# A change to a kernel

A Trainium2 kernel in raw Bass. Each change is traced through the code before it is run; then its result is given, and at the end why.

## The inputs

From the reference program:

~~~python
D_MODEL = 1024
BATCH = 1
SEQ = 512
DEPTH = 1
DEC_BATCH = 8
DEC_SEQ = 4
PAST_LEN = 4096
PAGE_SIZE = 128
H_RET = 4
DK_RET = D_MODEL // H_RET
DV_RET = 2 * DK_RET
D_RET_QK = H_RET * DK_RET
D_RET_V = H_RET * DV_RET
RET_CHUNK = 128
ROPE_BASE = 10000.0
GN_EPS = 1e-5
D_RNN = 1536
RNN_BLOCK = 128
N_RNN_BLOCKS = D_RNN // RNN_BLOCK
CONV_W = 4
LRU_C = 8.0
D_FF = -(-8 * D_MODEL // (3 * 256)) * 256
RMS_EPS = 1e-6
IN_WIDTHS = (D_RET_QK, D_RET_QK, D_RET_V, D_RET_V, D_RNN, D_RNN)
N_IN = sum(IN_WIDTHS)
SPLITS = tuple(int(s) for s in np.cumsum(IN_WIDTHS)[:-1])
kernel_name = "retnet_rglru_parallel_gated_decoder_step"
~~~

The reference program's inputs, by name, type and shape:

~~~text
x_prompt: float32 [1, 512, 1024]
x_sample: float32 [8, 4, 1024]
state_ret: float32 [1, 8, 4, 256, 512]
state_rnn_h: float32 [1, 8, 1536]
state_rnn_conv: float32 [1, 8, 3, 1536]
c_prompt: float32 [1, 1024]
c_sample: float32 [8, 1024]
w_ada: float32 [1, 1024, 6144]
b_ada: float32 [1, 6144]
norm_pre_mix: float32 [1, 1024]
norm_post_mix: float32 [1, 1024]
norm_pre_ffn: float32 [1, 1024]
norm_post_ffn: float32 [1, 1024]
w_in: float32 [1, 1024, 9216]
ret_gn_w: float32 [1, 2048]
w_br_ret: float32 [1, 2048, 1024]
conv_w: float32 [1, 4, 1536]
conv_b: float32 [1, 1536]
w_rg_a: float32 [1, 12, 128, 128]
b_rg_a: float32 [1, 1536]
w_rg_x: float32 [1, 12, 128, 128]
b_rg_x: float32 [1, 1536]
lru_param: float32 [1, 1536]
w_br_rnn: float32 [1, 1536, 1024]
w_mgate: float32 [1, 1024, 2048]
b_mgate: float32 [1, 2048]
w_out: float32 [1, 1024, 1024]
w_ffn_in: float32 [1, 1024, 5632]
w_ffn_out: float32 [1, 2816, 1024]
~~~

## The kernel

This version passes the check below. Parts that the changes do not touch are left out, as marked.

~~~python
from contextlib import ExitStack
import math
import numpy as np
import concourse.bass as bass
from concourse import mybir
ALU = mybir.AluOpType
ACT = mybir.ActivationFunctionType
F32 = mybir.dt.float32
F32R = mybir.dt.float32r
P = 128
D = 1024
KD = D // P
SEQ = 512
# ... lines 14 to 16 left out
T = SEQ + NS
HALF = T // 2
NSEQ = 1 + NB
PAST = 4096
H = 4
DK = 256
DV = 512
# ... lines 24 to 27 left out
JT = SEQ // P
ET = DV // P
# ... lines 30 to 40 left out
CON = {}
# ... lines 42 to 73 left out
        self.bank = {}
# ... lines 75 to 98 left out
        for side, key in enumerate(keys):
# ... lines 100 to 106 left out
        self.bank[key] = (b, self.uses[b])
# ... lines 108 to 111 left out
LAST_PARTS = (slice(0, 352), slice(352, T))
# ... lines 113 to 120 left out
BLOCK = KD // 2 * P
def retention_units(h):
    after = {("v", 0): [], ("v", 1): ["tv0"], ("v", 2): ["tv1"], ("v", 3): ["tv2"], ("k", 0): ["tv3", "tvs"],
             ("q", 0): ["tk"]}
    if h:
        after[("v", 0)].append("mean")
        after[("v", 2)].append("var")
        after.update({("br", 1): ["p0"], ("br", 3): ["sc", "b0"], ("br", 5): ["b1", "p1"], ("br", 7): ["o01", "b2"],
                      ("g", 0): ["b3", "o23", "p2"], ("g", 1): ["fs", "b4"], ("g", 2): ["b5", "p3"],
                      ("g", 3): ["b6", "os", "b7"]})
    else:
        after.update({("g", 0): ["p0", "sc", "b0"], ("g", 1): ["o01", "b1", "p1", "o2", "b2"],
# ... lines 133 to 135 left out
def head_tiles(h):
    tiles = [("v", e) for e in range(ET)] + [("k", 0), ("k", 1), ("q", 0), ("q", 1)]
    if h:
        tiles += [("br", m) for m in range(KD)]
    return tiles + [("g", e) for e in range(ET)]
# ... lines 141 to 155 left out
def make_plan():
    pl = Plan()
    ring = [0]
    def bank(key):
# ... lines 160 to 164 left out
    def br_tile(h, m):
        if m % 2 == 0:
            pl.add_slab(("br", h, m // 2, "w"), ET * 2 * P)
        pl.add_tile(("br", h, m))
        pl.step(("br", h, m // 2, "w"), ("br", h, m))
    def mean(h):
        for half in range(2):
            bank(("mu", h, half))
    def var(h):
        for half in range(2):
            bank(("ss", h, half))
    def unit(h, name):
        if name == "tk":
            bank(("tk", h, 0))
            bank(("tk", h, 1))
            bank(("tks", h))
        elif name == "var":
            var(h - 1)
        elif name[0] == "t":
            bank(("tvs", h) if name == "tvs" else ("tv", h, int(name[2])))
        elif name == "sc":
            for j in range(JT):
                bank(("sc", h, j))
            bank(("scs", h))
        elif name[0] == "o" and name != "os":
            for c in name[1:]:
                bank(("o", h, int(c)))
        elif name == "fs":
            for d in range(2):
                bank(("fs", h, d))
        elif name[0] == "b":
            for d in range(2):
                bank(("sn", h, int(name[1]), d))
        elif name == "os":
            bank(("os", h))
        elif name == "mean":
# ... lines 201 to 211 left out
    for m in range(KD):
        pl.add_tile(("bn", m))
        for i, n in enumerate(BN_PARTS):
# ... lines 215 to 220 left out
        after = retention_units(h)
# ... lines 222 to 248 left out
    for name, m, half in held:
        pl.step((name, m, "w", 0), (name, m, half))
    for key in (("post", 0), ("pre2", 0), ("post", 1), ("pre2", 1)):
        bank(key)
    for half in range(2):
# ... lines 254 to 260 left out
    pl.banks_before = list(pl.uses)
# ... lines 262 to 265 left out
    for i, n in enumerate(FO_PARTS):
# ... lines 267 to 270 left out
    for half in range(2):
        bank(("post2", half))
    return pl
def slab_source(w, key):
# ... lines 275 to 291 left out
    off = sum(FO_PARTS[:key[3]]) * P
    return w["w_fo"][key[1], :, off:off + FO_PARTS[key[3]] * P]
def hybrid_layer_kernel(nc, w, out):
    pl = make_plan()
    def val(table, key):
        at, n = table[key]
        return slice(at, at + n)
    with ExitStack() as top:
        def sem(name):
            return top.enter_context(nc.semaphore(name))
        def sb(ctx, name, shape, dt=F32):
            return ctx.enter_context(nc.sbuf_tensor(name, shape, dt))
        ps = top.enter_context(nc.psum_tensor("ps", [P, 8, 512], F32))
        h_scope = ExitStack()
        h_mem = sb(h_scope, "h_mem", [P, 2, KD, T])
        h_scope.close()
# ... lines 308 to 324 left out
        start = ExitStack()
# ... lines 326 to 332 left out
        start.close()
        gbr_scope = ExitStack()
        gbr = sb(gbr_scope, "gbr", [P, KD, T])
        rnn = ExitStack()
# ... lines 337 to 342 left out
        rec = ExitStack()
# ... lines 344 to 354 left out
        h0a = sb(rec, "h0a", [P, NB])
        rec.close()
        ada_more = sb(rnn, "ada_more", [P, ADA_RING - ADA_EARLY, COLS])
        rnn.close()
        ret = ExitStack()
        acc = sb(ret, "acc", [P, KD, T])
# ... lines 361 to 378 stand in the diff
        os_tok = rot[:, 0, 0:DV]
        dec = sb(ret, "dec", [P, SEQ])
        cosin = sb(ret, "cosin", [P, 2, T])
        state = sb(ret, "state", [P, STATES, 2, DV])
        turning = ExitStack()
        v3 = sb(turning, "v3", [P, ET, 3 * NS])
        k3 = sb(turning, "k3", [P, 2, 3 * NS])
        turning.close()
        f_out = pm[:, 0:2 * DV].rearrange("p (d e) -> p d e", d=2)
        ret.close()
        gbr_scope.close()
        ffn = ExitStack()
        norm = ExitStack()
# ... lines 392 to 395 left out
        norm.close()
# ... lines 397 to 400 left out
        early = ExitStack()
# ... lines 402 to 407 left out
        early.close()
        a_scope = ExitStack()
        a_mem = sb(a_scope, "a_mem", [P, 2, NF, T])
        a_scope.close()
# ... lines 412 to 416 left out
        ffn.close()
# ... lines 418 to 435 left out
        dve_step, act_step, pool_step = sem("dve_step"), sem("act_step"), sem("pool_step")
# ... lines 437 to 447 left out
        eps_ready, z_ready, c4_ready = sem("eps_ready"), sem("z_ready"), sem("c4_ready")
        hist_ready, tails_saved = sem("hist_ready"), sem("tails_saved")
        xc_ready, u_ready, e_ready, su_ready = sem("xc_ready"), sem("u_ready"), sem("e_ready"), sem("su_ready")
        ix_ready = sem("ix_ready")
        scanned, last_saved, y_ready = sem("scanned"), sem("last_saved"), sem("y_ready")
        q_ready, k_ready, qc_ready = sem("q_ready"), sem("k_ready"), sem("qc_ready")
# ... lines 454 to 459 stand in the diff
        s1_in = [sem(f"s1_in{i}") for i in range(2)]
        s3_in = [sem(f"s3_in{i}") for i in range(2)]
        s1_added = [sem(f"s1_added{i}") for i in range(2)]
        s3_added = [sem(f"s3_added{i}") for i in range(2)]
        a22_in = sem("a22_in")
        y_normed, y_added = sem("y_normed"), sem("y_added")
# ... lines 466 to 473 left out
        def ccol(name, i=0, n=None, rows=P):
            a, k = CON[name]
            n = k if n is None else n
            return con[0:rows, a + i:a + i + n]
        def halves(ap):
            return ap.rearrange("p (a c) -> p a c", a=2)
        def out_tile(key):
            p = pl.tile[key] % 2
            return ps[:, 2 * p:2 * p + 2, 0:HALF]
        def out_part(part):
            n = LAST_PARTS[part].stop - LAST_PARTS[part].start
            return ps[:, 2 * (pl.tile[("fo", KD - 1)] % 2) + part, 0:n]
        def out_half(key):
            pair, side = pl.half_tile[key]
            return ps[:, 2 * (pl.tile[pair] % 2) + side, 0:HALF]
# ... lines 489 to 505 left out
        def block_columns(w, h, name, k):
            if name == "A22":
                at = HALF + k % 2 * P
                return h[:, k // 2, at:at + P]
            slab, side = {"A11": (0, 0), "A12": (0, 1), "S1": (1, 0), "S3": (1, 1), "S2": (2, 0), "S4": (2, 1)}[name]
            at = side * BLOCK + k * P
            return w[:, place_of(slab), at:at + P]
# ... lines 513 to 527 left out
        def cols_of(half):
            return slice(half * HALF, (half + 1) * HALF)
        def prompt_of(half):
            return slice(half * HALF, HALF if half == 0 else SEQ)
# ... lines 532 to 545 left out
        def wait_full(eng, key):
            b, u = pl.bank[key]
            eng.wait_ge(bank_full[b], u + 1)
        def freed(key):
            b, u = pl.bank[key]
            return bank_free[b], u + 1
        def wait_freed(eng, key):
            eng.wait_ge(*freed(key))
# ... lines 554 to 567 left out
            return work[:, (4, 5, 0, 1)[k], :]
        def raw_slab(i):
            kind, n = pl.place[i]
            if kind == "early":
                return early_raw0[:, n, :] if n < 4 else early_raw1[:, n - 4, :], early_in[n], 16, None
            return raw[:, n % RAW, :], raw_in[n % RAW], 16 * (n // RAW + 1), pl.kinds[kind][n - RAW] if n >= RAW else None
# ... lines 574 to 582 stand in the diff
            eng.wait_ge(stored, 16)
            wait_pair(eng, ("adt", ADA_BLOCKS - 1))
        class Own:
            def __init__(self, eng, step):
                self.eng, self.step, self.count = eng, step, {}
            def done(self, ins, signal=None, value=None, wait=True):
# ... lines 589 to 596 left out
        def _(sp):
# ... lines 598 to 648 left out
            for h in range(H):
                load_to(pl.slab[("k", h, 0, "w", 0)])
                if h:
                    wait_freed(sp, ("sc", h - 1, JT - 1))
# ... lines 653 to 689 left out
            for i, ks in enumerate(LAST_TILES):
# ... lines 691 to 694 left out
        def _(pe):
# ... lines 696 to 699 left out
            def three_passes(dst, s, wcol, x_hi, x_lo, first, last):
                hi, lo, _ = parts_of(s)
                whi, wlo = hi[:, wcol:wcol + P], lo[:, wcol:wcol + P]
                for j, (a, b) in enumerate(((whi, x_hi), (whi, x_lo), (wlo, x_hi))):
# ... lines 704 to 707 left out
            def part_passes(dst, s, wcol, x_hi, x_lo, cols, first, last):
                hi, lo, _ = parts_of(s)
                whi, wlo = hi[:, wcol:wcol + P], lo[:, wcol:wcol + P]
                for j, (a, b) in enumerate(((whi, x_hi), (whi, x_lo), (wlo, x_hi))):
                    mm = nc.tensor.matmul(dst, a, b[:, cols], start=first and j == 0, stop=last and j == 2)
                return mm
            def project(key, parts, hi, lo, ready=None, base=0, after=None, before_last=None, each=None):
# ... lines 715 to 717 left out
                k, total = 0, sum(parts)
                for i, n in enumerate(parts):
# ... lines 720 to 734 left out
            def take_bank(key):
                b, u = pl.bank[key]
                if u:
                    pe.wait_ge(bank_free[b], u)
                return ps[:, b, :], bank_full[b]
            def take_pair(key):
# ... lines 741 to 743 left out
                return ps[:, 2 * p:2 * p + 2, :], pair_full[p]
            def modulation(bank, k, slab, last):
                for g in range(GROUPS):
                    mm = nc.tensor.matmul(ps[g * ROWS:(g + 1) * ROWS, bank, 0:ADA_COLS], c_rows[:, k, :],
                                          slab[:, g * ADA_COLS:(g + 1) * ADA_COLS], start=k == 0, stop=k == KD - 1,
                                          skip_group_check=True)
                mm.then_inc(last, 1)
            def ada_turn(rows, dst, signal):
                for j in range(ADA_COLS // P):
                    mm = nc.tensor.transpose(dst[:, j * P:(j + 1) * P], rows[:, j * P:(j + 1) * P], ccol("ident"))
                mm.then_inc(signal, 1)
            def add_squares(half, ks):
                if ks[0] == 0:
                    take_bank(("pre2", half))
                dst, full = ps[:, pl.bank[("pre2", half)][0], :], bank_full[pl.bank[("pre2", half)][0]]
                for k in ks:
                    pe.wait_ge(xsq_ready, KD * half + k + 1)
                    mm = nc.tensor.matmul(dst[:, 0:HALF], ccol("ones"), x1_sq[:, k, :], start=k == 0, stop=k == KD - 1)
                if k == KD - 1:
                    mm.then_inc(full, 1)
            def total_part(key, cols, value):
                pe.wait_ge(norm_summed, value)
                dst, full = take_bank(key)
                nc.tensor.matmul(dst[:, 0:cols.stop - cols.start], ccol("ones"), rsn[:, cols], start=True,
                                 stop=True).then_inc(full, 1)
            pe.wait_ge(con_in, 16)
            for k in range(KD):
                pe.wait_ge(sq_ready, k + 1)
                for half in range(2):
                    mm = nc.tensor.matmul(ps[:, 6 + half, 0:HALF], ccol("ones"),
# ... lines 774 to 777 left out
            def turn_first(b):
                pe.wait_ge(row_ready, b + 1)
                ada_turn(ada_row0[:, b, :], ps[:, 4 + b, :], turned0)
# ... lines 781 to 808 left out
            def recurrent_gates(n):
# ... lines 810 to 812 left out
                for g, name in enumerate(("r", "i")):
# ... lines 814 to 832 left out
            for m in range(KD):
                def modulate(part, m=m):
                    for j, (b, k) in enumerate(later_slabs(m, part)):
# ... lines 836 to 845 left out
            def branch(h, m):
                if m == 0:
                    pe.wait_ge(r_ready, ET * (h + 1))
# ... lines 849 to 852 left out
                for k in range(ET):
                    mm = three_passes(out_tile(key), s, (k * 2 + m % 2) * P, r_hi[:, k, :],
                                      r_lo[:, k, :], k == 0, k == ET - 1)
                mm.then_inc(multiplied, 1)
            def total(keys, src, ready, value):
                pe.wait_ge(ready, value)
                for half, key in enumerate(keys):
                    dst, full = take_bank(key)
                    nc.tensor.matmul(dst[:, 0:HALF], ccol("ones"), src[:, half * HALF:(half + 1) * HALF],
# ... lines 862 to 866 left out
            def turn_v(h, e):
                wait_took(pe, ("v", h, e))
                dst, full = take_bank(("tv", h, e))
                for j in range(JT):
                    mm = nc.tensor.transpose(dst[:, j * P:(j + 1) * P], vf[:, e % 2, j * P:(j + 1) * P], ccol("ident"))
                mm.then_inc(full, 1)
            def turn_samples(key, src, n):
                dst, full = take_bank(key)
                for d in range(n):
                    mm = nc.tensor.transpose(dst[0:3 * NS, d * P:(d + 1) * P], src[:, d, :], ccol("ident"))
                mm.then_inc(full, 1)
            def turn_k(h):
                pe.wait_ge(k_ready, h + 1)
                for half in range(2):
                    dst, full = take_bank(("tk", h, half))
                    for j in range(2):
                        for d in range(2):
                            mm = nc.tensor.transpose(dst[:, j * DK + d * P:j * DK + (d + 1) * P],
                                                     k_r[:, d, (2 * half + j) * P:(2 * half + j + 1) * P],
                                                     ccol("ident"))
# ... lines 887 to 889 left out
            def score(h):
                pe.wait_ge(q_ready, h + 1)
                for j in range(JT):
                    dst, full = take_bank(("sc", h, j))
                    for d in range(2):
                        mm = nc.tensor.matmul(dst[:, 0:SEQ - j * P], k_r[:, d, j * P:(j + 1) * P],
                                              q_r[:, d, j * P:SEQ], start=d == 0, stop=d == 1)
                    mm.then_inc(full, 1)
                dst, full = take_bank(("scs", h))
                for d in range(2):
                    mm = nc.tensor.matmul(dst[0:NS, 0:NS], k_r[:, d, SEQ:T], q_r[:, d, SEQ:T],
# ... lines 901 to 916 stand in the diff
                    wait_freed(pe, ("tk", h, half))
# ... lines 918 to 925 stand in the diff
                    if h:
                        wait_freed(pe, ("os7", h - 1))
                    pe.wait_ge(qc_ready, h + 1)
                for b in (2 * pair, 2 * pair + 1):
                    u = h * NB + b
                    pe.wait_ge(s_loaded[u % STATES], 16 * (u // STATES + 1))
                for b in (2 * pair, 2 * pair + 1):
                    u = h * NB + b
                    for d in range(2):
                        g = 2 * (b % 2) + d
                        nc.tensor.matmul(ps[g * NS:(g + 1) * NS, 7, :], q_st[:, d, NS * b:NS * (b + 1)],
                                         state[:, u % STATES, d, :], start=pair == 0, stop=pair == NB // 2 - 1 and g > 0,
                                         skip_group_check=True)
# ... lines 939 to 950 left out
            def within_samples(h):
                wait_freed(pe, ("scs", h))
                wait_freed(pe, ("tvs", h))
                nc.tensor.matmul(ps[0:NS, 7, :], pms[:, :], v_raw[0:NS, :], start=False, stop=True,
                                 skip_group_check=True).then_inc(bank_full[7], 1)
            def turn_outputs(h):
                wait_freed(pe, ("os7", h))
                dst, full = take_bank(("os", h))
                for e in range(ET):
                    mm = nc.tensor.transpose(dst[:, e * P:(e + 1) * P], os_tok[:, e * P:(e + 1) * P], ccol("ident"))
                mm.then_inc(full, 1)
            def unit(h, name):
                if name == "tk":
                    turn_k(h)
                elif name == "var":
                    var_sums(h - 1)
                elif name == "tvs":
                    pe.wait_ge(v3_ready, ET * (h + 1))
                    turn_samples(("tvs", h), v3, ET)
                elif name[0] == "t":
                    turn_v(h, int(name[2]))
                elif name == "sc":
                    score(h)
                elif name[0] == "o" and name != "os":
                    outputs(h, [int(c) for c in name[1:]])
                elif name == "fs":
                    final_state(h)
                elif name[0] == "p":
                    cross(h, int(name[1]))
                elif name[0] == "b":
                    sample(h, int(name[1]))
                elif name == "os":
                    turn_outputs(h)
                elif name == "mean":
# ... lines 985 to 1012 left out
            for i, key in enumerate(held_halves()):
# ... lines 1014 to 1040 left out
            def product(bank, block, name, add=False):
                for k in range(KD // 2):
                    whi, wlo = (block_columns(w, h, block, k) for w, h in ((w_hi, h_hi), (w_lo, h_lo)))
                    xh, xl = x_block(h_hi, x_hi, name)[:, k, :], x_block(h_lo, x_lo, name)[:, k, :]
                    for j, (a, b) in enumerate(((whi, xh), (whi, xl), (wlo, xh))):
                        mm = nc.tensor.matmul(ps[:, bank, 0:HALF], a, b, start=not add and k == 0 and j == 0,
                                              stop=k == KD // 2 - 1 and j == 2, skip_group_check=True)
# ... lines 1048 to 1084 left out
            for half in range(2):
                k = 0
                for i, n in enumerate(FO_PARTS):
# ... lines 1088 to 1101 left out
            nc.tensor.matmul(dst, ccol("ones"), rsn[:, cols], start=True, stop=False)
            pe.wait_ge(sq_ready, SQUARES)
            nc.tensor.matmul(dst, ccol("ones"), sqn[:, (KD - 1) % 2, cols], start=False, stop=True).then_inc(full, 1)
        @block.scalar
        def _(act):
# ... lines 1107 to 1110 left out
            def split_to(s):
                while nxt[0] <= s and nxt[0] < len(pl.slabs):
# ... lines 1113 to 1121 left out
                    A(hi[:, 0:cols], src[:, 0:cols], ACT.Copy).then_inc(hi_ready, 1)
# ... lines 1123 to 1125 left out
            def evacuate(key, dst, func=ACT.Copy, **kw):
                wait_tile(act, key)
                do(A(halves(dst), out_tile(key), func, **kw), *took(key), wait=False)
            def hi_of_first(part):
                act.wait_ge(samples_ready, part + 1)
                for k in range(part * KD // 2, (part + 1) * KD // 2):
                    if k % 2:
                        x = x_in[:, k, 0:SEQ]
                        do(A(x, x, ACT.Identity, scale=scale1[:, k, 0:1], bias=mod[:, k, 0:1]))
                    else:
                        act.wait_ge(modulated, k // 2 + 1)
                    do(A(h_hi[:, k, :], x_in[:, k, :], ACT.Copy), h_hi_ready, wait=False)
            def std(key, half, dst, n, eps, cols=None):
                wait_full(act, (*key, half))
                b = pl.bank[(*key, half)][0]
                cols = cols_of(half) if cols is None else cols
                do(A(dst[:, cols], ps[:, b, 0:cols.stop - cols.start], ACT.Sqrt, bias=eps[:, 0:1], scale=1.0 / n),
                   *freed((*key, half)), wait=False)
# ... lines 1144 to 1152 left out
            do(A(tiny[:, 1, 0:NR], tiny[:, 0, 0:NR], ACT.Exp, scale=-1.0), lru_e, wait=False)
# ... lines 1154 to 1157 left out
            do(A(halves(rs_in[:]), ps[:, 6:8, 0:HALF], ACT.Sqrt, bias=eps_rms[:, 0:1], scale=1.0 / D), std_ready,
               wait=False)
            for b in range(FIRST_BLOCKS):
                act.wait_ge(block_done, KD * (b + 1))
                do(A(ada_row0[:, b, :], ps[:, (2, 7)[b], 0:ADA_COLS], ACT.Copy), row_ready, wait=False)
                split_to(pl.slab[(("xr", "gr")[b], 0, "w", 0)])
                hi_of_first(b)
            def gates(n):
# ... lines 1166 to 1172 left out
                do(A(halves(rr[:, n % 2, :]), ps[:, 4:6, 0:HALF], ACT.Sigmoid, bias=vcol("b_a", n)),
                   *pair_freed(("r", n)))
                wait_pair(act, ("i", n))
                do(A(halves(i), ps[:, 6:8, 0:HALF], ACT.Sigmoid, bias=vcol("b_x", n)), *pair_freed(("i", n)),
                   wait=False)
                do(A(u, rr[:, n % 2, :], ACT.Tanh, scale=c4[:, n:n + 1]), u_ready)
            def roots(tiles):
                for n in tiles:
                    do(A(ee[:, n % 2, :], rr[:, n % 2, :], ACT.Exp, scale=c2n[:, n:n + 1]), e_ready, wait=False)
                for n in tiles:
                    do(A(su[:, n % 2, :], uu[:, n % 2, :], ACT.Sqrt), su_ready, wait=False)
            def modulation_rows(b):
# ... lines 1185 to 1187 left out
                do(A(ada_row[:, :], ps[:, 4, 0:ADA_COLS], ACT.Copy), *pair_freed(("ad", b)), wait=False)
            act.wait_ge(h_ready, KD)
            for n in range(NR):
# ... lines 1191 to 1198 left out
                do(A(halves(xc[:, n % 2, :]), t, ACT.Identity, scale=vcol("conv_w", 4 * n + 3), bias=vcol("conv_b", n)),
                   wait=False)
                do(A(xp[:, n % 2, 3:3 + HALF], t[:, 0, :], ACT.Copy), wait=False)
                do(A(xp[:, n % 2, 3 + HALF:3 + SEQ], t[:, 1, 0:SEQ - HALF], ACT.Copy), wait=False)
                do(A(xs[:, n % 2, :, 3:3 + TS], t[:, 1, SEQ - HALF:HALF].rearrange("p (b t) -> p b t", t=TS),
                     ACT.Copy), *took(("xr", n)), wait=False)
# ... lines 1205 to 1222 left out
            def gn_squares(h):
# ... lines 1224 to 1227 left out
                for k in range(ET):
                    do(A(square_of(k), oo[:, k, :], ACT.Square), o_squared, wait=False)
            def turned(key, dst, src, **kw):
                wait_full(act, key)
                do(A(dst, src, ACT.Copy, **kw), *freed(key), wait=False)
            def spare(key):
                return ps[:, pl.bank[key][0], :]
            def evacuate_head(name, h, i):
                key = (name, h, i)
                if name == "v":
                    if i >= 2 or h:
                        wait_full(act, ("tv", h, i - 2) if i >= 2 else ("tv", h - 1, i + 2))
                        act.wait_ge(v3_ready, ET * h + i - 1)
                    evacuate(key, vf[:, i % 2, :])
                elif name == "g":
                    if h:
                        act.wait_ge(r_ready, ET * h)
                    evacuate(key, gs[:, i, :], ACT.Silu)
            def unit(h, name):
                if name == "var":
                    for half in range(2):
                        std(("ss", h - 1), half, rs_gn, DV, eps_gn)
                elif name == "tvs":
                    if h:
                        act.wait_ge(vst_ready, h)
                    turned(("tvs", h), v_raw[:, :], spare(("tvs", h))[0:3 * NS, :])
                elif name == "tk":
                    if h:
                        wait_full(act, ("fs", h - 1, 1))
# ... lines 1257 to 1273 stand in the diff
                    for o in (int(c) for c in name[1:]):
                        turned(("o", h, o), oo[:, o, 0:SEQ], spare(("o", h, o)))
                elif name == "fs":
                    for d in range(2):
                        if h:
                            act.wait_ge(f_stored[d], 16 * h)
                        turned(("fs", h, d), f_out[:, d, :], spare(("fs", h, d)))
                        wait_freed(act, ("fs", h, d))
                        act.dma_start(out["rp"][h, d * P:(d + 1) * P, :], f_out[:, d, :]).then_inc(f_stored[d], 16)
                elif name == "p3":
                    turned(("os7", h), os_tok, ps[:, 7, :])
                elif name == "mean":
# ... lines 1286 to 1298 left out
            for m in range(KD):
                ahead(("ga", m))
                if m == 0:
                    act.wait_ge(v3_ready, ET * H)
                    act.wait_ge(k3_ready, H)
                if m == 6:
                    act.wait_ge(r_ready, ET * H)
# ... lines 1306 to 1310 left out
            for m in range(KD):
                split_to(pl.slab[("br", H - 1, m // 2, "w")] + AHEAD)
                act.wait_ge(mixed, m + 1)
                do(A(h_hi[:, m, :], acc[:, m, :], ACT.Copy), mix_hi_ready, wait=False)
            def gated(name, m, gate, added):
# ... lines 1316 to 1320 left out
                do(A(mo[:, m, 0:HALF], t[:, 0, :], ACT.Copy, scale=gate[:, m, 0:1]), wait=False)
                do(A(mo[:, m, HALF:SEQ], t[:, 1, 0:SEQ - HALF], ACT.Copy, scale=gate[:, m, 0:1]), wait=False)
                do(A(mo[:, m, SEQ:T], t[:, 1, SEQ - HALF:HALF], ACT.Copy), *took((name, m)), wait=False)
            def gated_half(name, m, half, t, gate, added, read):
# ... lines 1325 to 1327 left out
                if half == 0:
                    do(A(mo[:, m, 0:HALF], t, ACT.Copy, scale=gate[:, m, 0:1]), *read, wait=False)
                    return
                do(A(mo[:, m, HALF:SEQ], t[:, 0:SEQ - HALF], ACT.Copy, scale=gate[:, m, 0:1]), wait=False)
                do(A(mo[:, m, SEQ:T], t[:, SEQ - HALF:HALF], ACT.Copy), *read, wait=False)
# ... lines 1333 to 1346 left out
            def keep(half):
                at = prompt_of(half)
                for k in range(KD):
                    act.wait_ge(h_ready, KD * (1 + half) + k + 1)
                    do(A(mo[:, k, at], mo[:, k, at], ACT.Identity, bias=mod[:, 3 * KD + k, 0:1]), h_kept, wait=False)
# ... lines 1352 to 1386 left out
            def hi_of_sum(i):
                act.wait_ge(x_summed, i + 1)
                name = ("XC", "XB", "XA", "XD")[i]
                do(A(x_block(None, x_hi, name), x_block(None, mo, name), ACT.Copy), x_hi_ready, wait=False)
# ... lines 1391 to 1400 left out
            def hi_of_blocks(p, slab):
# ... lines 1402 to 1407 left out
                elif slab == 1:
                    act.wait_ge(s1_added[u], loaded)
                    act.wait_ge(s3_added[u], loaded)
                elif slab == 2:
# ... lines 1412 to 1416 left out
                elif slab < 3:
# ... lines 1418 to 1420 left out
                do(A(blocks_to(w_hi, h_hi, slab), blocks_from(p, slab), ACT.Copy), blocks_hi, wait=False)
            def copy_part(p, i, product):
# ... lines 1423 to 1426 left out
                do(A(copied(i), ps[:, t if i == 1 else q, 0:HALF], ACT.Copy), part_copied, wait=False)
# ... lines 1428 to 1430 left out
            def hi_of_gated(p):
                act.wait_ge(pair_gated, p + 1)
                do(A(a_hi[:, FIRST + p, :], a_tmp[:, 0, :], ACT.Copy), a_hi_ready, wait=False)
# ... lines 1434 to 1465 left out
            for part, cols in enumerate(LAST_PARTS):
# ... lines 1467 to 1470 left out
                do(A(mo[:, last, cols.start:end], t[:, 0:end - cols.start], ACT.Copy, scale=gate2[:, last, 0:1]),
                   *((None, None) if part else (mo_ready, 2)), wait=False)
                if part:
                    do(A(mo[:, last, SEQ:T], t[:, SEQ - cols.start:T - cols.start], ACT.Copy), *took(("fo", last)),
# ... lines 1475 to 1477 left out
        def _(dve):
# ... lines 1479 to 1482 left out
            def split_to(s):
                while nxt[0] <= s and nxt[0] < len(pl.slabs):
# ... lines 1485 to 1488 left out
                    V.tensor_tensor(lo[:, 0:cols], raw_slab(i)[0][:, 0:cols], hi[:, 0:cols].bitcast(F32),
                                    ALU.subtract).then_inc(lo_ready, 1)
# ... lines 1491 to 1493 left out
            def split_x(hi, lo, x, signal):
                do(V.tensor_copy(hi, x))
                do(V.tensor_tensor(lo, x, hi.bitcast(F32), ALU.subtract), signal)
# ... lines 1497 to 1500 left out
            def lo_of_input(first, x, k):
                dve.wait_ge(h_hi_ready, first + k + 1)
                do(V.tensor_tensor(h_lo[:, k, :], x, h_hi[:, k, :].bitcast(F32), ALU.subtract), h_ready)
# ... lines 1504 to 1528 left out
            def first_input(part):
                ks = slice(part * KD // 2, (part + 1) * KD // 2)
                dve.wait_ge(turned0, part + 1)
                for n in (0, 1):
                    do(add_bias(KD * n + ks.start, ps[:, 4 + part, :], 2 * n, 2))
# ... lines 1534 to 1585 left out
            def ada_out(b):
                wait_pair(dve, ("adt", b))
                do(add_bias(KD * b, ps[:, 6, :], 0, GROUPS), *pair_freed(("adt", b)))
# ... lines 1589 to 1617 left out
            def rope(name, h, i):
# ... lines 1619 to 1625 left out
                else:
                    do(V.tensor_tensor(halves(rot[:, 0, :]), x, sin, ALU.mult), wait=False)
                    do(V.tensor_tensor(halves(rot[:, 1, :]), x, cos, ALU.mult), *took((name, h, 1)))
                    do(V.tensor_tensor(dst[:, 0, :], dst[:, 0, :], rot[:, 0, :], ALU.subtract), wait=False)
                    do(V.tensor_tensor(dst[:, 1, :], dst[:, 1, :], rot[:, 1, :], ALU.add), signal)
            def spread_queries(h):
                cross = ccol("cross", h * NS, NS).unsqueeze(1).to_broadcast([P, 2, NS])
# ... lines 1633 to 1637 left out
            def centre(h):
                for half in range(2):
# ... lines 1640 to 1642 left out
                    mu = ps[:, pl.bank[key][0], 0:HALF].unsqueeze(1).to_broadcast([P, ET, HALF])
                    do(V.scalar_tensor_tensor(x, mu, -1.0 / DV, x, ALU.mult, ALU.add), *freed(key))
            def add_tiles(h):
                wait_full(dve, ("os", h))
                parts = ps[:, pl.bank[("os", h)][0], :].rearrange("p (e g c) -> p e c g", e=ET, c=NS)
                do(V.tensor_reduce(oo[:, :, SEQ:T], parts, mybir.AxisListType.X, ALU.add), *freed(("os", h)))
                for e in range(ET):
# ... lines 1650 to 1652 left out
            def add_squares(h):
                dve.wait_ge(o_squared, ET * (h + 1))
                do(V.tensor_tensor(rot, rot, q_r, ALU.add))
                do(V.tensor_tensor(rot[:, 0, :], rot[:, 0, :], rot[:, 1, :], ALU.add), sq_summed)
            def normalise(h, part):
# ... lines 1658 to 1663 left out
                for e in ((0,), (1, 2), (3,))[part]:
                    x = oo[:, e, :]
                    do(V.scalar_tensor_tensor(x, x, vcol("gn", ET * h + e), rs_gn, ALU.mult, ALU.mult))
                    do(V.tensor_tensor(x, x, gs[:, e, :], ALU.mult))
                    split_x(r_hi[:, e, :], r_lo[:, e, :], x, r_ready)
# ... lines 1669 to 1687 left out
            def lo_of_mix(m):
                dve.wait_ge(mix_hi_ready, m + 1)
                do(V.tensor_tensor(h_lo[:, m, :], acc[:, m, :], h_hi[:, m, :].bitcast(F32), ALU.subtract), mix_ready)
            def decay_scores(h):
                dve.wait_ge(dec_in, 16 * (h + 1))
                if h:
                    wait_full(dve, ("o", h - 1, ET - 1))
                    for d in range(2):
                        dve.wait_ge(f_stored[d], 16 * h)
# ... lines 1697 to 1708 stand in the diff
                do(V.tensor_tensor(v_st[NS:2 * NS, :], v_raw[NS:2 * NS, :], v_st[NS:2 * NS, :].bitcast(F32),
                                   ALU.subtract), vst_ready)
            def update_state(h, b):
                u = h * NB + b
                for d in range(2):
                    key = ("sn", h, b, d)
                    wait_full(dve, key)
                    do(V.scalar_tensor_tensor(state[:, u % STATES, d, :], state[:, u % STATES, d, :], gamma(h) ** TS,
                                              ps[:, pl.bank[key][0], :], ALU.mult, ALU.add), *freed(key),
# ... lines 1718 to 1725 left out
            for h in range(H):
                after = retention_units(h)
                for name, i in head_tiles(h):
# ... lines 1729 to 1736 left out
                        rope(name, h, i)
                    if (name, i) == ("q", 1):
                        if h:
                            wait_full(dve, ("os7", h - 1))
                        spread_queries(h)
                        split_sample_values(h)
# ... lines 1743 to 1748 stand in the diff
                            add_tiles(h)
                        elif u == "mean":
                            centre(h - 1)
                    if h and (name, i) == ("v", 1):
                        add_squares(h - 1)
                    if h and (name, i) in NORMALISE_AFTER:
# ... lines 1755 to 1776 left out
            whole = slice(0, T)
# ... lines 1778 to 1794 left out
            def second_input(half, between=None):
                at = prompt_of(half)
                for k in range(KD + 1):
                    if k < KD:
                        do(V.scalar_tensor_tensor(mo[:, k, at], xr_[:, k, at], scale2[:, k, 0:1], rsn[:, at], ALU.mult,
# ... lines 1800 to 1802 left out
                    if k:
                        dve.wait_ge(h_hi_ready, KD * (1 + half) + k)
                        do(V.scalar_tensor_tensor(h_lo[:, k - 1, at], mo[:, k - 1, at], mod[:, 3 * KD + k - 1, 0:1],
                                                  h_hi[:, k - 1, at].bitcast(F32), ALU.add, ALU.subtract), h_ready)
# ... lines 1807 to 1842 left out
            def samples_of_second():
# ... lines 1844 to 1846 left out
                do(V.tensor_tensor(h_lo[:, :, SEQ:T], hs2, h_hi[:, :, SEQ:T].bitcast(F32), ALU.subtract))
# ... lines 1848 to 1851 left out
            def sums_of_input():
# ... lines 1853 to 1855 left out
                do(V.tensor_tensor(b11, b11, b12, ALU.subtract), x_summed)
                do(V.tensor_tensor(b12, b22, b12, ALU.subtract), x_summed)
                do(V.scalar_tensor_tensor(b22, b11, -1.0, b22, ALU.mult, ALU.subtract), x_summed)
                do(V.scalar_tensor_tensor(b21, b22, -1.0, b21, ALU.mult, ALU.subtract), x_summed)
            def lo_of_sum(i):
                name = ("XC", "XB", "XA", "XD")[i]
                dve.wait_ge(x_hi_ready, i + 1)
                do(V.tensor_tensor(x_block(None, x_lo, name), x_block(None, mo, name),
                                   x_block(None, x_hi, name).bitcast(F32), ALU.subtract), x_ready)
# ... lines 1865 to 1872 left out
            def lo_of_blocks(p, slab):
# ... lines 1874 to 1877 left out
                do(V.tensor_tensor(blocks_to(w_lo, h_lo, slab), blocks_from(p, slab),
                                   blocks_to(w_hi, h_hi, slab).bitcast(F32), ALU.subtract), blocks_ready)
            gate, up = a_tmp[:, 0, :], a_tmp[:, 1, :]
            def first_row(p, half):
# ... lines 1882 to 1884 left out
                do(V.tensor_tensor(gate[:, cols_of(half)], copied((0, 2)[half]), ps[:, (s, t)[half], 0:HALF], ALU.add),
# ... lines 1886 to 1889 left out
            def gated_pair(p):
                dve.wait_ge(half_gated, 2 * EARLY + p + 1)
                dve.wait_ge(product_done, products_until(p, 7))
                for half in range(2):
                    g = gate[:, cols_of(half)]
                    u = up[:, cols_of(1)] if half else ps[:, product_banks(p)[0], 0:HALF]
                    do(V.scalar_tensor_tensor(g, u, -1.0, g, ALU.mult, ALU.mult), pair_gated if half else banks_read)
            def lo_of_gated(p):
                dve.wait_ge(a_hi_ready, p + 1)
                do(V.tensor_tensor(a_lo[:, FIRST + p, :], gate, a_hi[:, FIRST + p, :].bitcast(F32), ALU.subtract), a_ready)
# ... lines 1900 to 1953 left out
            def add_last(ks):
                at = LAST_PARTS[1]
                y, x = mo[:, ks, at], xr_[:, ks, at]
                r = rsn[:, at].unsqueeze(1).to_broadcast([P, ks.stop - ks.start, at.stop - at.start])
# ... lines 1958 to 1975 left out
        def _(pool):
# ... lines 1977 to 2031 left out
            for h in range(H):
                for e in range(ET):
                    wait_took(pool, ("v", h, e))
                    if h and e == 0:
                        wait_full(pool, ("tvs", h - 1))
# ... lines 2037 to 2077 left out
def constants():
    con = np.zeros((P, NCON), np.float32)
    def put(name, rows, a):
        at, n = CON[name]
# ... lines 2082 to 2102 left out
    kk, mm = w.shape
    return w.reshape(kk // P, P, mm // P, P).transpose(2, 1, 0, 3).reshape(mm // P, P, kk)
def kernel(**inputs):
# ... lines 2106 to 2108 left out
    at = {}
# ... lines 2110 to 2148 left out
    arrays, ins, dst = {}, {}, {}
# ... lines 2150 to 2153 left out
    for name, shape in outs.items():
        dst[name] = nc.dram_tensor(f"out_{name}", shape, F32, kind="ExternalOutput").ap()
# ... lines 2156 to 2164 left out
~~~

## The check

Each version is built for the chip and then run in the instruction-level simulator with its race detector on. The run must end, and the outputs must be finite and agree with the reference within bounds. A version can fail by a data race, a semaphore race, a deadlock, NaN or inf, wrong values, a read of memory that it has not written, or a refusal by the build. The simulator fills memory that was never written with NaN and refuses most reads of bytes that still belong to an earlier tile.

## Change 1, to the kernel above

~~~diff
--- before.py
+++ after.py
@@ -361,18 +361,26 @@
         work = sb(ret, "work", [P, 8, T])
         q_r, k_r, rot, vf = work[:, 0:2, :], work[:, 2:4, :], work[:, 4:6, :], work[:, 6:8, :]
         rs_gn = rot[:, 0, :]
-        r_hi = sb(ret, "r_hi", [P, ET, T], F32R)
-        r_lo = sb(ret, "r_lo", [P, ET, T], F32R)
+        r_scope = ExitStack()
+        r_hi = sb(r_scope, "r_hi", [P, ET, T], F32R)
+        r_lo = sb(r_scope, "r_lo", [P, ET, T], F32R)
+        r_scope.close()
         gs = sb(ret, "gs", [P, ET, T])
         oo = sb(ret, "oo", [P, ET, T])
-        v_tok = sb(ret, "v_tok", [P, JT, DV])
-        k_tok = sb(ret, "k_tok", [P, JT, DK])
+        v_hi = sb(ret, "v_hi", [P, JT, DV], F32R)
+        v_lo = sb(ret, "v_lo", [P, JT, DV], F32R)
+        k_hi = sb(ret, "k_hi", [P, JT, DK], F32R)
+        k_lo = sb(ret, "k_lo", [P, JT, DK], F32R)
         v_raw = sb(ret, "v_raw", [3 * NS, DV])
         v_st = sb(ret, "v_st", [3 * NS, DV], F32R)
         k_raw = sb(ret, "k_raw", [3 * NS, DK])
         k_msk = sb(ret, "k_msk", [3 * NS, DK])
         k_st = sb(ret, "k_st", [3 * NS, 2, DK], F32R)
+        pm_scope = ExitStack()
+        pm_lo = sb(pm_scope, "pm_lo", [P, sum(SEQ - j * P for j in range(JT))], F32R)
+        pm_scope.close()
         pm = sb(ret, "pm", [P, sum(SEQ - j * P for j in range(JT))])
+        pm_hi = sb(ret, "pm_hi", [P, sum(SEQ - j * P for j in range(JT))], F32R)
         pms = sb(ret, "pms", [NS, NS])
         q_st = sb(ret, "q_st", [P, 2, NB * (NS + TS)])
         q_x = sb(ret, "q_x", [P, 2, NS])
@@ -454,6 +462,8 @@
         k3_ready, v3_ready = sem("k3_ready"), sem("v3_ready")
         vst_ready, kst_ready = sem("vst_ready"), sem("kst_ready")
         r_ready = sem("r_ready")
+        v_hi_ready, k_hi_ready, pm_hi_ready, pm_ready = (sem(n) for n in ("v_hi_ready", "k_hi_ready", "pm_hi_ready",
+                                                                          "pm_ready"))
         mixed, mix_hi_ready, mix_ready, x1_ready = (sem(n) for n in ("mixed", "mix_hi_ready", "mix_ready", "x1_ready"))
         a_ready, y_done = sem("a_ready"), sem("y_done")
         a11_in = [sem(f"a11_in{i}") for i in range(2)]
@@ -574,9 +584,9 @@
         def late_slab(n):
             i = n % ADA_RING
             return ada_late[:, i, :] if i < ADA_EARLY else ada_more[:, i - ADA_EARLY, :]
-        def scores(j):
+        def scores(table, j):
             at = sum(SEQ - i * P for i in range(j))
-            return pm[:, at:at + SEQ - j * P]
+            return table[:, at:at + SEQ - j * P]
         def rnn_memory_free(eng):
             for m in (KD - 2, KD - 1):
                 wait_took(eng, ("bn", m))
@@ -901,16 +911,16 @@
                                           start=d == 0, stop=d == 1)
                 mm.then_inc(full, 1)
             def outputs(h, tiles):
-                for j in range(JT):
-                    wait_freed(pe, ("sc", h, j))
+                pe.wait_ge(pm_ready, JT * (h + 1))
                 for o in range(ET):
                     wait_freed(pe, ("tv", h, o))
                 for o in tiles:
                     dst, full = take_bank(("o", h, o))
                     for j in range(JT):
-                        mm = nc.tensor.matmul(dst[:, j * P:SEQ], v_tok[:, j, o * P:(o + 1) * P],
-                                              scores(j), start=j == 0, stop=j == JT - 1,
-                                              skip_group_check=True)
+                        for i, (v, s) in enumerate(((v_hi, pm_hi), (v_hi, pm_lo), (v_lo, pm_hi))):
+                            mm = nc.tensor.matmul(dst[:, j * P:SEQ], v[:, j, o * P:(o + 1) * P], scores(s, j),
+                                                  start=j == 0 and i == 0, stop=j == JT - 1 and i == 2,
+                                                  skip_group_check=True)
                     mm.then_inc(full, 1)
             def final_state(h):
                 for half in range(2):
@@ -918,8 +928,9 @@
                 for d in range(2):
                     dst, full = take_bank(("fs", h, d))
                     for j in range(JT):
-                        mm = nc.tensor.matmul(dst[:, :], k_tok[:, j, d * P:(d + 1) * P], v_tok[:, j, :],
-                                              start=j == 0, stop=j == JT - 1)
+                        for i, (k, v) in enumerate(((k_hi, v_hi), (k_hi, v_lo), (k_lo, v_hi))):
+                            mm = nc.tensor.matmul(dst[:, :], k[:, j, d * P:(d + 1) * P], v[:, j, :],
+                                                  start=j == 0 and i == 0, stop=j == JT - 1 and i == 2)
                     mm.then_inc(full, 1)
             def cross(h, pair):
                 if pair == 0:
@@ -1257,17 +1268,22 @@
                         act.wait_ge(kst_ready, NB * h)
                     for half in range(2):
                         wait_full(act, ("tk", h, half))
-                        do(A(k_tok[:, 2 * half, :], spare(("tk", h, half))[:, 0:DK], ACT.Copy,
-                             scale=ccol("kdec", 2 * half * H + h, 1)), wait=False)
-                        turned(("tk", h, half), k_tok[:, 2 * half + 1, :], spare(("tk", h, half))[:, DK:2 * DK],
-                               scale=ccol("kdec", (2 * half + 1) * H + h, 1))
+                        for j in (2 * half, 2 * half + 1):
+                            at = j % 2 * DK
+                            do(A(k_hi[:, j, :], spare(("tk", h, half))[:, at:at + DK], ACT.Copy,
+                                 scale=ccol("kdec", j * H + h, 1)), k_hi_ready, wait=False)
                     turned(("tks", h), k_raw[:, :], spare(("tks", h))[0:3 * NS, 0:DK])
                 elif name[0] == "t":
                     e = int(name[2])
                     if h and e == 0:
                         wait_full(act, ("fs", h - 1, 1))
-                    turned(("tv", h, e), v_tok[:, :, e * P:(e + 1) * P],
-                           spare(("tv", h, e)).rearrange("p (j c) -> p j c", j=JT))
+                    wait_full(act, ("tv", h, e))
+                    do(A(v_hi[:, :, e * P:(e + 1) * P], spare(("tv", h, e)).rearrange("p (j c) -> p j c", j=JT), ACT.Copy),
+                       v_hi_ready, wait=False)
+                elif name == "sc":
+                    for j in range(JT):
+                        wait_freed(act, ("sc", h, j))
+                        do(A(scores(pm_hi, j), scores(pm, j), ACT.Copy), pm_hi_ready, wait=False)
                 elif name[0] == "o" and name != "os":
                     if h:
                         act.wait_ge(r_ready, ET * h)
@@ -1697,12 +1713,28 @@
                 for j in range(JT):
                     key = ("sc", h, j)
                     wait_full(dve, key)
-                    do(V.tensor_tensor(scores(j), ps[:, pl.bank[key][0], 0:SEQ - j * P],
+                    do(V.tensor_tensor(scores(pm, j), ps[:, pl.bank[key][0], 0:SEQ - j * P],
                                        dec[:, 0:SEQ - j * P], ALU.mult), *freed(key), wait=False)
                 key = ("scs", h)
                 wait_full(dve, key)
                 do(V.tensor_tensor(pms[:, :], ps[0:NS, pl.bank[key][0], 0:NS],
                                    ccol("sdec", h * NS, NS, NS), ALU.mult), *freed(key), wait=False)
+                for j in range(JT):
+                    dve.wait_ge(pm_hi_ready, JT * h + j + 1)
+                    do(V.tensor_tensor(scores(pm_lo, j), scores(pm, j), scores(pm_hi, j).bitcast(F32), ALU.subtract),
+                       pm_ready, wait=False)
+            def lo_of_values(h, e):
+                key, at = ("tv", h, e), slice(e * P, (e + 1) * P)
+                dve.wait_ge(v_hi_ready, ET * h + e + 1)
+                do(V.tensor_tensor(v_lo[:, :, at], ps[:, pl.bank[key][0], :].rearrange("p (j c) -> p j c", j=JT),
+                                   v_hi[:, :, at].bitcast(F32), ALU.subtract), *freed(key), wait=False)
+            def lo_of_keys(h):
+                for j in range(JT):
+                    key, at = ("tk", h, j // 2), j % 2 * DK
+                    dve.wait_ge(k_hi_ready, JT * h + 2 * (j // 2) + 2)
+                    do(V.scalar_tensor_tensor(k_lo[:, j, :], ps[:, pl.bank[key][0], at:at + DK],
+                                              ccol("kdec", j * H + h, 1), k_hi[:, j, :].bitcast(F32), ALU.mult,
+                                              ALU.subtract), *(freed(key) if j % 2 else (None, None)), wait=False)
             def split_sample_values(h):
                 wait_freed(dve, ("tvs", h))
                 do(V.tensor_copy(v_st[:, :], v_raw[:, :]))
@@ -1743,6 +1775,10 @@
                     for u in after.get((name, i), ()):
                         if u == "sc":
                             decay_scores(h)
+                        elif u == "tk":
+                            lo_of_keys(h)
+                        elif u[0] == "t" and u != "tvs":
+                            lo_of_values(h, int(u[2]))
                         elif u[0] == "b":
                             update_state(h, int(u[1]))
                         elif u == "os":
~~~

### Trace

1. The hunks, in order.
- Allocation: `r_hi`/`r_lo` go in `r_scope`, closed before `gs` and `oo`. `v_tok`/`k_tok` become `v_hi, v_lo, k_hi, k_lo` in F32R. `pm_lo` goes in `pm_scope`, closed before `pm`. `pm_hi` is new.
- Four semaphores are added: `v_hi_ready, k_hi_ready, pm_hi_ready, pm_ready`.
- `scores` takes a table.
- PE: `outputs` and `final_state` use three F32R passes. `outputs` waits on `pm_ready`, no longer on the `sc` frees.
- ACT: it writes `k_hi`, `v_hi`, `pm_hi` and no longer frees `tk` and `tv`.
- DVE: `pm_lo`, `lo_of_values` and `lo_of_keys` are new; DVE now frees `tv` and `tk`.
- DVE dispatch gains `tk` and `tv`.

2. Space. NS = 8*4 = 32, so T = 544 and a [P, 4, 544] fp32 tile takes 8704 bytes per partition. Closing `r_scope` gives back 17408. Added: `v_lo` 4*512*4 = 8192, `k_lo` 4*256*4 = 4096, `pm_hi` (512+384+256+128)*4 = 5120. The sum is 17408, so the end of `ret` does not move. `pm_lo` costs nothing. No growth.

3. Aliases. `gs` lands exactly on `r_hi` and `oo` exactly on `r_lo`, since shapes and order match. Does `normalise` destroy its own inputs? For each e it multiplies `x = oo[:, e, :]` by `gs[:, e, :]`, then `split_x` copies x to `r_hi[:, e, :]` (over `gs[e]`, already consumed) and writes `r_lo[:, e, :] = x - hi` over x. Each element is read and written at the same address by one instruction. Each `do` has the default wait, so the copy is complete before the subtract. Values survive.

4. Can ACT overwrite `r_hi` through `gs` while PE reads it? Head h=1 has tiles v, k, q, br0..br7, then g. `evacuate_head("g")` waits for `r_ready >= 4h` and, through `wait_tile`, for the g tile's matmuls. PE computes g0 after br7, and the Trainium skill's TensorE page says matmuls start and complete in program order. All `branch` reads of `r_hi` precede g0's completion.

5. The same question for `oo` over `r_lo`. For h > 0 the first output unit is `("br", 7): ["o01", "b2"]`. ACT's copy into `oo[:, o, 0:SEQ]` waits for the bank of `("o", h, o)` to be full, and those matmuls follow the last branch tile. `add_tiles` writes `oo[:, :, SEQ:T]` only after `("os", h)`, attached to g3. For h = 0 no branch has run. For h = 3 the final branches come in the tail, with no later head to write `gs` or `oo`. Ordered.

6. Keys. ACT on half 0 writes j = 0, 1, each raising `k_hi_ready`; half 1 does j = 2, 3. DVE waits for `JT*h + 2*(j//2) + 2`: at h=0, 2, 2, 4, 4; at h=3, 14, 14, 16, 16. Thus both ACT reads of a bank are complete before DVE reads it, which excludes an ACT/DVE bank collision. The columns `at` are 0, 256 on both engines. The free comes on odd j, after the even j op in DVE's FIFO. `final_state` therefore sees both `k_lo` pieces. Each vector instruction has one PSUM tensor; `kdec` is a [P,1] scalar and `k_hi` is in SBUF, all legal.

7. Values. DVE waits for `4h + e + 1`, from the one ACT increment per e. Free is now after `v_lo`. `outputs` waits for all four `tv` frees, so hi and lo are both present. `final_state` follows on PE. Overwrite at h+1: ACT at e == 0 still waits for `("fs", h-1, 1)` full, hence the last readers of `v_hi` and `v_lo` are done; DVE inherits this through `v_hi_ready`. `k_hi` keeps the same `fs` wait.

8. Scores. DVE writes `pm` and frees `sc` j; ACT waits for that free, copies to `pm_hi`, raises `pm_hi_ready`; DVE waits `JT*h + j + 1`, then writes `pm_lo` over `pm`. Is DVE reading its own unfinished `pm`? The free fired on the write's completion, ACT observed it, and DVE observed ACT. Closed by that chain. `pm_ready` reaches 4(h+1), the value PE awaits. `pm` and `pm_hi` reuse in the next head follows DVE's wait for `("o", h-1, ET-1)` full.

9. `f_out` is `pm[:, 0:1024]`, now also the bytes of `pm_lo`. ACT writes it after `("fs", h, d)` is full, which PE computes after the outputs, as `("g",1): ["fs", ...]` follows `("g",0): [..."o23"...]`. Head 0's remaining order is left out. The next `decay_scores` waits `f_stored >= 16h` for both d.

10. Does the new DVE-ACT exchange deadlock? DVE in `decay_scores` first does all four `pm` pieces and `pms`, then waits for ACT. ACT's `sc` unit needs only the frees already given. DVE in `lo_of_keys` needs ACT's `tk`, which needs PE's transposes, the old head's `fs`, and `kst_ready >= NB*h` from the previous head. PE's transposes need `k_ready`, raised by rope of k1 before this unit. At `("v",1)`, DVE takes `tv0` before `add_squares(h-1)`; ACT's place for `gn_squares` is left out, but `centre(h-1)`, attached to v0, already ran. No cycle is visible.

11. Arithmetic. hi*hi, hi*lo, lo*hi is the same scheme as `three_passes`. For `outputs`, start occurs only at j = 0, i = 0 over all 512 columns; later passes write 512, 384, 256, 128 columns and accumulate on set bits. The stop is at j = 3, i = 2. Both matmul operands are F32R. The k split uses `ps*kdec - k_hi`, matching ACT's scale. Values hold.

12. Moved addresses. `gs` and `oo` take the old r slots, `v_hi`/`v_lo` fall in the old `gs`/`oo` area, and `v_raw` to `pm` move down by 5120 bytes; `pms` stays. Is `v_hi` early against the rnn buffers below? `tv0` follows tile v1, and taking v0 and v1's alternating pairs requires bn6 and bn7 to have been taken, so PE and the branch evacuation are past. Output DMAs from the rnn scope, and the tail's waits before the ffn buffers replace `f_out`, are on omitted lines; they cannot decide against the change.

13. Weighing. Every printed count matches, space is neutral, and no printed hazard is open. The riskiest new access is ACT's `gs` write over `r_hi`; `wait_tile` on the g tile, computed after br7, closes it. Residual risk lies in the moved buffers against neighbouring scopes. The forecast is a pass.

Verdict before the run: it passes the check (chance of passing: 80 in 100).

### Result

The version passed the check. It also gave the right result on a Trainium2 chip.

## Why change 1 passed

A near version failed with a data race:

~~~text
PsumBankConflict: PSUM bank conflict (core 0): DVE READ(ps) and the earlier Activation READ(ps) both use PSUM bank 6, partitions 0-31, and nothing orders them: the earlier instruction is Activation instruction #226 and engine DVE is only synchronized with Activation instructions through #225.
Prior Instruction I-11986 : ACT Activation out=[dt.float32r@k_hi_set+256:[[1024, 128], [1, 256]]] in=[dt.float32@ps_set+3328:[[4096, 128], [1, 256]], 0, dt.float32@con_set+260:[[560, 128], [1, 1]], 0] func=ActivationFunctionType.Copy  update:S[k_hi_ready]++1
[cut]
~~~

From that version to this one:

~~~diff
--- before.py
+++ after.py
@@ -1732,5 +1732,5 @@
                 for j in range(JT):
                     key, at = ("tk", h, j // 2), j % 2 * DK
-                    dve.wait_ge(k_hi_ready, JT * h + j + 1)
+                    dve.wait_ge(k_hi_ready, JT * h + 2 * (j // 2) + 2)
                     do(V.scalar_tensor_tensor(k_lo[:, j, :], ps[:, pl.bank[key][0], at:at + DK],
                                               ccol("kdec", j * H + h, 1), k_hi[:, j, :].bitcast(F32), ALU.mult,
~~~

The most fragile new place is the split of the keys. One PSUM bank of `("tk", h, half)` holds two key blocks. ACT reads it twice, at columns 0 to 255 and then 256 to 511, and each copy into `k_hi` raises `k_hi_ready` by 1. DVE then reads the same bank for `k_lo`. The line `dve.wait_ge(k_hi_ready, JT * h + 2 * (j // 2) + 2)` gives 2, 2, 4, 4 at h = 0, so both ACT reads of a bank are over before DVE's first.

The near version waited for `JT * h + j + 1`: 1, 2, 3, 4. The data for j = 0 was ready at 1, but ACT's copy for j = 1 was still unordered. The message names that copy: I-11986 writes `k_hi_set+256` from `ps_set+3328`, and 3328 = 6 * 512 + 256, bank 6. It is ACT #226, while DVE was synchronised through #225. The pair touches different columns, and both are reads.

The deciding rule is in the message and in the Trainium skill's PSUM page: two engines may not use one bank and quadrant at the same time, reads against reads included. `lo_of_values` needs no rounding up, because each `tv` bank has a single ACT read, counted by `ET * h + e + 1`. The near version on a chip: not run.

The trace in hindsight. The forecast was right. Step 6 decided it: it listed the waits 2, 2, 4, 4 and 14, 14, 16, 16, which recount correctly, and named the ACT/DVE bank collision they exclude, the very fault of the near version. Step 12 rested on left-out lines for the buffers that moved down by 5120 bytes, and steps 9 and 10 left head 0's order and the place of `gn_squares` open. The pass settles these for the simulator's run, and the chip gave the right result.

To carry over. When a second engine starts to read a PSUM bank that another engine reads in several pieces, check that its wait covers the last of those reads of the bank, not only the piece whose data it needs.
